# A change to a kernel

A Trainium2 kernel in Tile for eight cores. Each change is traced through the code before it is run; then its result is given, and at the end why.

## The inputs

From the reference program:

~~~python
D_MODEL = 1024
BATCH = 1
SEQ = 512
DEPTH = 1
N_META = 16
CHUNK = 128
PAD = CHUNK - N_META
RET_HEADS = 4
RET_DK = D_MODEL // RET_HEADS
RET_DV = 2 * RET_DK
SB_HEADS = D_MODEL // 64
SB_DH = 64
D_FF = -(-8 * D_MODEL // (3 * 256)) * 256
ROPE_BASE = 10000.0
NORM_EPS = 1e-6
GN_EPS = 1e-5
PROJ_SPLIT = (
    RET_HEADS * RET_DK,
    RET_HEADS * RET_DK,
    RET_HEADS * RET_DV,
    RET_HEADS * RET_DV,
    SB_HEADS * SB_DH,
    SB_HEADS * SB_DH,
    SB_HEADS * SB_DH,
    D_MODEL,
    D_MODEL,
)
PROJ_WIDTH = sum(PROJ_SPLIT)
kernel_name = "hybrid_retention_stickbreaking_block"
_drawn_inputs = setup_float32
def setup_float32(seed: int = 0) -> dict:
    key = jax.random.key(0)
    ks = jax.random.split(key, 12)
    f32 = jnp.float32
    nrm = lambda k, shape, fan: jax.random.normal(k, shape, f32) * (fan ** -0.5)
    gain = lambda k: 1.0 + 0.02 * jax.random.normal(k, (DEPTH, D_MODEL), f32)
    return {
        "x": jax.random.normal(ks[0], (BATCH, SEQ, D_MODEL), f32),
        "meta_tokens": jax.random.normal(ks[1], (N_META, D_MODEL), f32),
        "w_in": nrm(ks[2], (DEPTH, D_MODEL, PROJ_WIDTH), D_MODEL),
        "w_ret_out": nrm(ks[3], (DEPTH, RET_HEADS * RET_DV, D_MODEL), RET_HEADS * RET_DV),
        "w_sb_out": nrm(ks[4], (DEPTH, SB_HEADS * SB_DH, D_MODEL), SB_HEADS * SB_DH),
        "w_out": nrm(ks[5], (DEPTH, D_MODEL, D_MODEL), D_MODEL),
        "w_ffn_in": nrm(ks[6], (DEPTH, D_MODEL, 2 * D_FF), D_MODEL),
        "w_ffn_out": nrm(ks[7], (DEPTH, D_FF, D_MODEL), D_FF),
        "norm_mix_pre": gain(ks[8]),
        "norm_mix_post": gain(ks[9]),
        "norm_ffn_pre": gain(ks[10]),
        "norm_ffn_post": gain(ks[11]),
    }
def setup_float32(seed=0):
    import zlib
    import numpy as np
    out = dict(_drawn_inputs(seed))
    spreads = {}
    factors = {'norm_mix_post': 3.466, 'norm_ffn_pre': 3.518, 'norm_ffn_post': 4.904}
    for name, (base, spread) in spreads.items():
        noise = np.random.default_rng([zlib.crc32(name.encode()), seed]).standard_normal(out[name].shape)
        drawn = base * np.exp(spread * noise) if base else spread * noise
        out[name] = __import__('jax').numpy.asarray(drawn.astype(out[name].dtype))
    for name, factor in factors.items():
        out[name] = (out[name] * factor).astype(out[name].dtype)
    return out
def setup_inputs():
    return {k: jnp.asarray(v).astype(jnp.bfloat16) for k, v in setup_float32(0).items()}
~~~

## The kernel

This version passes the check below.

~~~python
import numpy as np
import ml_dtypes
from concourse import mybir, bass
AF = mybir.ActivationFunctionType
ALU = mybir.AluOpType
BF = mybir.dt.bfloat16
F32 = mybir.dt.float32
ALL = [list(range(8))]
NEG = -1.0e30
def input_shard_spec():
    return {}
def _tables():
    bf = ml_dtypes.bfloat16
    half = 128
    inv = 10000.0 ** (-np.arange(half, dtype=np.float64) / half)
    pos = np.concatenate([np.arange(512) + 16, np.arange(16)]).astype(np.float64)
    ang = inv[:, None] * pos[None, :]
    rot = np.concatenate([np.cos(ang), np.sin(ang)], axis=1)
    decay = np.zeros((4, 128, 1024))
    s = np.arange(128)[:, None].astype(np.float64)
    t = np.arange(512)[None, :].astype(np.float64)
    for h in range(4):
        lg = np.log1p(-(2.0 ** (-5.0 - h)))
        decay[h, :, :512] = np.where(t >= s, np.exp(lg * np.maximum(t - s, 0)), 0.0) / 16.0
        decay[h, :16, 512:] = np.exp(lg * (16 + t - s[:16])) / 16.0
    i = np.arange(128)
    ident = np.eye(128)
    tri = -(i[:, None] >= i[None, :]).astype(np.float64)
    ones = -np.ones((128, 128))
    mask = np.where(i[:, None] >= i[None, :], NEG, 0.0)
    pair = (i[:, None] % 64 == i[None, :] % 64).astype(np.float64)
    seg = lambda n: np.concatenate([np.full((n, 16), v) for v in (1, 0, 2, 0)], axis=1)
    trim = np.zeros((128, 64))
    trim[0:16, 0:16] = trim[32:48, 32:48] = tri[:16, :16]
    mats = np.concatenate([ident, tri, ones, mask, trim, -1.0 * (seg(128) == 1), -1.0 * (seg(128) == 2), np.zeros((128, 64)), pair], axis=1)
    return rot.astype(bf), decay.astype(bf), mats.astype(bf)
def kernel(tc, ins, outs):
    nc = tc.nc
    rot_np, decay_np, mats_np = _tables()
    rot_d = nc.inline_tensor(rot_np, name="rot_tab")
    decay_d = nc.inline_tensor(decay_np, name="decay_tab")
    mats_d = nc.inline_tensor(mats_np, name="mats_tab")
    pid = nc.sync.partition_id()
    head = pid // 2
    x, meta = ins["x"], ins["meta_tokens"]
    w_in = ins["w_in"]
    import contextlib
    with contextlib.ExitStack() as es:
        es.enter_context(tc.manual_schedule(engines={mybir.EngineType.PE}))
        pool = es.enter_context(tc.sbuf_pool(name="sb", bufs=1))
        ps = es.enter_context(tc.psum_pool(name="ps", bufs=8))
        tags = {"rn": "w_sq", "th": "w_sq", "u": "w_sk", "sgx": "w_sk", "sgo": "w_sv", "gown": "xm", "gall": "rsb", "ysnd": "rot", "traw": "dec", "tg": "dec", "tall": "junk2", "aall": "w_rv", "w_fo1": "w_ro", "ms_": "sqT", "mg": "skT", "uT": "graw", "xs": "t0", "h2all": "t0", "w_fo2": "w_so", "hnT": "t3", "rall": "t3",
                "w_rk": "t4", "w_fa": "t4", "w_rq": "t5", "w_fb": "t5", "r1": "t6", "tha": "t6", "r2": "t7", "sa": "t7",
                "r3": "t8", "act": "t8", "tmpp1": "ta", "tmpp3": "ta", "krc": "tb", "qrc": "tb",
                "krs": "tc", "qrs": "tc", "kraw": "td", "h1": "td", "qraw": "te", "yall": "te"}
        def T(shape, dt, name):
            return pool.tile(shape, dt, name=name, tag=tags.get(name, name))
        def P(shape=(128, 512), dt=F32):
            return ps.tile(list(shape), dt, name="bank", tag="bank")
        load = nc.sync.dma_start
        def after(ld, other):
            tc.add_manual_dep(ld.ins, other.ins.name, mybir.DependencyInfo(mybir.DependencyClass.Sync, mybir.DependencyReason.DATA), reason="load after exchange")
        mats = T([128, 7, 128], BF, "mats")
        xs = T([128, 4, 1024], BF, "xs")
        load(out=xs[:, 0, :], in_=x[0, 0:128, :])
        nc.scalar.dma_start(out=mats[:], in_=mats_d[:, :].rearrange("p (a b) -> p a b", a=7))
        for c in range(1, 4):
            load(out=xs[:, c, :], in_=x[0, 128 * c:128 * (c + 1), :])
        xm = T([48, 1024], BF, "xm")
        nc.gpsimd.memset(xm[:], 0.0)
        nc.scalar.dma_start(out=xm[0:16, :], in_=meta[:, :])
        nc.scalar.dma_start(out=xm[32:48, :], in_=meta[:, :])
        ident, tri, nones, mask = (mats[:, i, :] for i in range(4))
        trim = mats[:64, 4, 0:64]
        nonem = (mats[:, 4, 64:128], mats[:, 5, 0:64])
        gpre = T([128, 8], BF, "gpre")
        nc.scalar.dma_start(out=gpre[:], in_=ins["norm_mix_pre"][0, :].rearrange("(k p) -> p k", p=128))
        def wload(name, col0, n, mult):
            t = T([128, 8, n], BF, name)
            load(out=t[:], in_=w_in[0, :, bass.ds(mult * n + col0, n)].rearrange("(k p) c -> p k c", p=128))
            return t
        w_sq = wload("w_sq", 6144, 128, pid)
        w_sk = wload("w_sk", 7168, 128, pid)
        w_sv = wload("w_sv", 8192, 128, pid)
        w_rk = wload("w_rk", 1024, 256, head)
        w_rq = wload("w_rq", 0, 256, head)
        rot = T([128, 2, 528], BF, "rot")
        load(out=rot[:], in_=rot_d[:, :].rearrange("p (a t) -> p a t", a=2))
        w_rv = wload("w_rv", 2048, 256, pid)
        dec = T([128, 2, 512], BF, "dec")
        load(out=dec[:], in_=decay_d[bass.ds(head, 1), :, :].rearrange("o p (a t) -> p (o a) t", a=2))
        w_rg = wload("w_rg", 4096, 256, pid)
        w_ga = wload("w_ga", 9216, 128, pid)
        w_gb = wload("w_gb", 10240, 128, pid)
        xo = T([128, 512], BF, "xo")
        gmp = T([128, 512], BF, "gmp")
        gfp = T([128, 512], BF, "gfp")
        for h in range(2):
            load(out=xo[64 * h:64 * h + 64, :], in_=x[0, bass.ds(pid * 64, 64), 512 * h:512 * h + 512])
            load(out=gmp[64 * h:64 * h + 64, :], in_=ins["norm_mix_post"][0:1, 512 * h:512 * h + 512].to_broadcast([64, 512]))
            load(out=gfp[64 * h:64 * h + 64, :], in_=ins["norm_ffn_post"][0:1, 512 * h:512 * h + 512].to_broadcast([64, 512]))
        gffn = T([128, 8], BF, "gffn")
        load(out=gffn[:], in_=ins["norm_ffn_pre"][0, :].rearrange("(k p) -> p k", p=128))
        w_so = T([128, 8, 1024], BF, "w_so")
        load(out=w_so[:], in_=ins["w_sb_out"][0].rearrange("(k p) c -> p k c", p=128))
        w_ro = T([128, 16, 1024], BF, "w_ro")
        for a in range(2):
            load(out=w_ro[:, 8 * a:8 * a + 8, :], in_=ins["w_ret_out"][0, 1024 * a:1024 * a + 1024, :].rearrange("(k p) c -> p k c", p=128))
        w_o = T([128, 8, 1024], BF, "w_o")
        load(out=w_o[:], in_=ins["w_out"][0, :, :].rearrange("(k p) c -> p k c", p=128))
        nhalf = T([128, 8], F32, "nhalf")
        nc.gpsimd.memset(nhalf[:], -0.5)
        hnT = T([128, 8, 560], BF, "hnT")
        junk = T([128, 1024], BF, "junk")
        junk2 = T([128, 1024], BF, "junk2")
        gpf = T([128, 8], F32, "gpf")
        nc.vector.tensor_copy(gpf[:], gpre[:])
        ssq = T([128, 5], F32, "ssq")
        nc.gpsimd.memset(ssq[:], 1.0)
        identf = T([128, 128], F32, "identf")
        pairm = T([128, 128], F32, "pairm")
        pts = [P((128, 2, 512), BF) for _ in range(4)]
        ptm = P((128, 8, 48), BF)
        def square(eng, src, p, c):
            if eng == "a":
                nc.scalar.activation(junk[:p], src, AF.Square, accum_out=ssq[:p, c:c + 1])
            else:
                nc.vector.scalar_tensor_tensor(junk2[:p], src, 1.0, src, op0=ALU.mult, op1=ALU.mult, accum_out=ssq[:p, c:c + 1])
        for c in range(4):
            for k in range(8):
                nc.tensor.transpose(pts[k // 2][:, k % 2, 128 * c:128 * c + 128], xs[:, c, 128 * k:128 * k + 128], ident)
        for k in range(8):
            nc.tensor.transpose(ptm[:, k, :], xm[:, 128 * k:128 * k + 128], ident[:48, :48])
        square("a", xs[:, 0, :], 128, 0)
        square("d", xs[:, 1, :], 128, 1)
        square("a", xs[:, 2, :], 128, 2)
        for k in range(8):
            if k % 2 == 0:
                nc.scalar.activation(hnT[:, k, 0:512], pts[k // 2][:, k % 2, :], AF.Copy, scale=gpf[:, k:k + 1])
            else:
                nc.vector.tensor_scalar(hnT[:, k, 0:512], pts[k // 2][:, k % 2, :], gpf[:, k:k + 1], None, op0=ALU.mult)
        square("d", xs[:, 3, :], 128, 3)
        square("a", xm[:], 48, 4)
        nc.vector.tensor_tensor(hnT[:, :, 512:560], ptm[:], gpre[:].unsqueeze(2).to_broadcast([128, 8, 48]), op=ALU.mult)
        nc.gpsimd.tensor_copy(identf[:], ident)
        nc.gpsimd.tensor_copy(pairm[:], mats[:, 6, :])
        ms5 = T([128, 5], F32, "ms5")
        rs5 = T([128, 5], F32, "rs5")
        rsq = T([128, 5], F32, "rsq")
        nc.vector.tensor_scalar(ms5[:], ssq[:], 1.0 / 1024, 1e-6, op0=ALU.mult, op1=ALU.add)
        nc.gpsimd.tensor_tensor(rs5[:], ms5[:], nhalf[:, 0:5], op=ALU.pow)
        def projT(w, lo, with_meta=False):
            b = P()
            for k in range(8):
                nc.tensor.matmul(b[:], lhsT=w[:, k, lo:lo + 128], rhs=hnT[:, k, 0:512], start=k == 0, stop=k == 7)
            m = None
            if with_meta:
                m = P((128, 16))
                for k in range(8):
                    nc.tensor.matmul(m[:], lhsT=w[:, k, lo:lo + 128], rhs=hnT[:, k, 512:528], start=k == 0, stop=k == 7)
            return b, m
        def vproj(w, n, mm):
            per = 512 // n
            out = []
            for g in range(4 // per):
                b = P((128, per, n))
                for i in range(per):
                    c = g * per + i
                    for k in range(8):
                        nc.tensor.matmul(b[:, i, :], lhsT=hnT[:, k, 128 * c:128 * c + 128], rhs=w[:, k, :], start=k == 0, stop=k == 7)
                out.append(b)
            m = P((mm, n))
            for k in range(8):
                nc.tensor.matmul(m[:], lhsT=hnT[:, k, 512:512 + mm], rhs=w[:, k, :], start=k == 0, stop=k == 7)
            return out, m
        def pairproj(wa, wb):
            out = []
            for g in range(2):
                b = P((128, 4, 128))
                for i in range(4):
                    t0 = 64 * (4 * g + i)
                    for k in range(8):
                        for a, w in ((0, wa), (1, wb)):
                            nc.tensor.matmul(b[64 * a:64 * a + 64, i, :], lhsT=hnT[:, k, t0:t0 + 64], rhs=w(k), start=k == 0, stop=k == 7)
                out.append(b)
            return out
        def exchange(dst, src):
            with tc.collective(replica_groups=ALL, shared_outs=[dst[:]], sems=1) as cc:
                i = cc.remote_dma_broadcast_einops(dst[:], src[:], remote_sem=cc.sems[0], rearrange="R p S f -> S p R f")
                cc.wait_inc(cc.sems[0], i, acquire=[dst[:]])
                return cc.last_trigger
        bq, _ = projT(w_sq, 0)
        rsb = T([128, 512], F32, "rsb")
        br = P()
        bk, m = projT(w_sk, 0, True)
        for c in range(4):
            nc.tensor.matmul(br[:, 128 * c:128 * c + 128], lhsT=rs5[:, c:c + 1].to_broadcast([128, 128]), rhs=identf[:], start=True, stop=True)
        brm = P((128, 16))
        nc.tensor.matmul(brm[:], lhsT=rs5[:16, 4:5].to_broadcast([16, 128]), rhs=identf[:16, :16], start=True, stop=True)
        nc.scalar.activation(rsb[:], br[:], AF.Copy)
        rsbm = T([128, 16], F32, "rsbm")
        nc.scalar.activation(rsbm[:], brm[:], AF.Copy)
        nc.vector.tensor_tensor(rsq[:], rs5[:], rs5[:], op=ALU.mult)
        sqT = T([128, 512], BF, "sqT")
        nc.vector.scalar_tensor_tensor(sqT[:], bq[:], 0.125, rsb[:], op0=ALU.mult, op1=ALU.mult)
        skT = T([128, 512], BF, "skT")
        nc.vector.tensor_tensor(skT[:], bk[:], rsb[:], op=ALU.mult)
        skm = T([128, 64], BF, "skm")
        nc.gpsimd.memset(skm[:], 0.0)
        for h in range(2):
            nc.vector.tensor_tensor(skm[64 * h:64 * h + 64, 32 * h:32 * h + 16], m[64 * h:64 * h + 64, :], rsbm[64 * h:64 * h + 64, :], op=ALU.mult)
        sv = T([128, 5, 128], BF, "sv")
        nc.gpsimd.memset(sv[:, 0, :], 0.0)
        (bv,), m = vproj(w_sv, 128, 48)
        for c in range(4):
            nc.vector.tensor_scalar(sv[:, 1 + c, :], bv[:, c, :], rs5[:, c:c + 1], None, op0=ALU.mult)
        for h in range(2):
            nc.vector.tensor_scalar(sv[32 * h:32 * h + 16, 0, 64 * h:64 * h + 64], m[32 * h:32 * h + 16, 64 * h:64 * h + 64], rs5[32 * h:32 * h + 16, 4:5], None, op0=ALU.mult)
        def q0(j):
            return max(j - 1, 0) * 128
        def nrow(j):
            return 16 if j == 0 else 128
        banks = [[(0, 1, 0)], [(1, 1, 0)], [(0, 2, 0), (0, 4, 384)], [(1, 2, 0), (1, 4, 384)], [(0, 3, 0)], [(1, 3, 0)]]
        where = {(h, j): (i, lo) for i, bk in enumerate(banks) for h, j, lo in bk}
        wide = [512, 512, 512, 512, 256, 256]
        spaT = T([128, 14, 512], BF, "spaT")
        sp, aT = spaT[:, 0:7, :], spaT[:, 7:14, :]
        def view(t, h, j, lo, hi):
            i, c = where[h, j]
            return t[:, i, c + lo - q0(j):c + hi - q0(j)]
        def zmm(group, tiles, final):
            todo = [(t, e) for t, i in zip(tiles, group) for e in banks[i]]
            todo.sort(key=lambda te: te[1][2])
            for t, (h, j, lo) in todo:
                n = 512 - q0(j)
                k0 = 128 * (j - 1)
                nc.tensor.matmul(t[:, lo:lo + n], lhsT=skT[64 * h:64 * h + 64, k0:k0 + 128], rhs=sqT[64 * h:64 * h + 64, q0(j):512], start=lo == 0, stop=False)
            for t, (h, j, lo) in todo:
                nc.tensor.matmul(t[:, lo:lo + 128], lhsT=ident, rhs=mask, start=False, stop=final and (lo > 0 or j != 2))
        def soft(group):
            tiles = [P() for _ in group]
            zmm(group, tiles, True)
            for t, i in zip(tiles, group):
                nc.scalar.activation(sp[:, i, 0:wide[i]], t[:, 0:wide[i]], AF.Softplus)
        def zmeta(stop):
            t = P()
            nc.tensor.matmul(t[:64, :], lhsT=skm[:], rhs=sqT[:], start=True, stop=stop)
            return t
        soft((0, 1))
        soft((2, 3))
        soft((4, 5))
        t = zmeta(True)
        nc.scalar.activation(sp[:64, 6, :], t[:64, :], AF.Softplus)
        r3 = T([128, 2, 512], BF, "r3")
        r2 = T([128, 2, 512], BF, "r2")
        r1 = T([128, 2, 512], BF, "r1")
        for h in range(2):
            for dst, j, src in ((r3, 3, None), (r2, 2, r3), (r1, 1, r2)):
                a0, a1 = q0(j), q0(j) + 128
                nc.gpsimd.tensor_copy(dst[:, h, a0:a1], view(sp, h, j, a0, a1))
                other = view(sp, h, 4, 384, 512) if src is None else src[:, h, a1:512]
                nc.vector.tensor_tensor(dst[:, h, a1:512], view(sp, h, j, a1, 512), other, op=ALU.add)
        def attn(group):
            tiles = [P() for _ in group]
            zmm(group, tiles, False)
            for t, i in zip(tiles, group):
                for h, j, lo in banks[i]:
                    n = 512 - q0(j)
                    nc.tensor.matmul(t[:, lo:lo + n], lhsT=tri, rhs=sp[:, i, lo:lo + n], start=False, stop=j == 4)
                    if j < 4:
                        src, t0 = {1: (r2, 128), 2: (r3, 256), 3: (None, 384)}[j]
                        rhs = view(sp, h, 4, 384, 512) if src is None else src[:, h, t0:512]
                        nc.tensor.matmul(t[:, lo + t0 - q0(j):lo + n], lhsT=nones, rhs=rhs, start=False, stop=j != 2)
                nc.scalar.activation(aT[:, i, 0:wide[i]], t[:, 0:wide[i]], AF.Exp)
        def attn_meta():
            t = zmeta(False)
            nc.tensor.matmul(t[:64, :], lhsT=trim, rhs=sp[:64, 6, :], start=False, stop=False)
            for h in range(2):
                nc.tensor.matmul(t[:64, :], lhsT=nonem[h], rhs=r1[:, h, :], start=False, stop=h == 1)
            nc.scalar.activation(aT[:64, 6, :], t[:64, :], AF.Exp)
        kraw = T([128, 2, 528], BF, "kraw")
        qraw = T([128, 2, 512], BF, "qraw")
        def rkp(i):
            b, m = projT(w_rk, 128 * i, True)
            nc.scalar.activation(kraw[:, i, 0:512], b[:], AF.Copy)
            nc.vector.tensor_copy(kraw[:, i, 512:528], m[:])
        def rqp(i):
            b, _ = projT(w_rq, 128 * i)
            nc.scalar.activation(qraw[:, i, :], b[:], AF.Copy)
        def rotate(raw, n, name):
            tcos = T([128, 2, n], BF, name + "c")
            tsin = T([128, 2, n], BF, name + "s")
            o = T([128, 2, n], BF, name)
            nc.vector.tensor_tensor(tcos[:], raw[:], rot[:, 0:1, 0:n].to_broadcast([128, 2, n]), op=ALU.mult)
            nc.vector.tensor_tensor(tsin[:], raw[:], rot[:, 1:2, 0:n].to_broadcast([128, 2, n]), op=ALU.mult)
            nc.vector.tensor_tensor(o[:, 0, :], tcos[:, 0, :], tsin[:, 1, :], op=ALU.subtract)
            nc.vector.tensor_tensor(o[:, 1, :], tcos[:, 1, :], tsin[:, 0, :], op=ALU.add)
            return o
        rkp(0)
        rkp(1)
        attn((0, 1))
        kr = rotate(kraw, 528, "kr")
        rqp(0)
        attn((2, 3))
        rqp(1)
        attn((4, 5))
        attn_meta()
        qr = rotate(qraw, 512, "qr")
        sso = T([128, 1], F32, "sso")
        mso = T([128, 1], F32, "mso")
        rso = T([128, 1], F32, "rso")
        r2o = T([128, 1], F32, "r2o")
        rho = T([128, 1], F32, "rho")
        c4o = T([128, 1], F32, "c4o")
        nc.vector.scalar_tensor_tensor(junk2[:, 0:512], xo[:], 1.0, xo[:], op0=ALU.mult, op1=ALU.mult, accum_out=sso[:])
        bo = P((128, 1))
        nc.tensor.matmul(bo[:], lhsT=pairm[:], rhs=sso[:], start=True, stop=True)
        nc.vector.tensor_scalar(mso[:], bo[:], 1.0 / 1024, 1e-6, op0=ALU.mult, op1=ALU.add)
        nc.gpsimd.tensor_tensor(rso[:], mso[:], nhalf[:, 0:1], op=ALU.pow)
        nc.vector.tensor_tensor(r2o[:], rso[:], rso[:], op=ALU.mult)
        nc.vector.tensor_scalar(rho[:], rso[:], 0.5, None, op0=ALU.mult)
        nc.vector.tensor_scalar(c4o[:], r2o[:], 4.0, None, op0=ALU.mult)
        rv = T([128, 5, 256], BF, "rv")
        bvs, m = vproj(w_rv, 256, 16)
        for g in range(2):
            nc.vector.tensor_copy(rv[:, 1 + 2 * g:3 + 2 * g, :], bvs[g][:])
        nc.vector.tensor_copy(rv[:16, 0, :], m[:])
        yb = P()
        nc.tensor.matmul(yb[:], lhsT=sv[:64, 0, :], rhs=aT[:64, 6, :], start=True, stop=False)
        for j in (1, 2, 3, 4):
            for h in range(2):
                nc.tensor.matmul(yb[64 * h:64 * h + 64, q0(j):512], lhsT=sv[:, j, 64 * h:64 * h + 64],
                                 rhs=view(aT, h, j, q0(j), 512), start=False, stop=j == 4)
        ysT = T([128, 512], BF, "ysT")
        nc.vector.tensor_copy(ysT[:], yb[:])
        ysall = T([128, 8, 64], BF, "ysall")
        exchange(ysall, ysT[:].rearrange("p (s f) -> p s f", s=8))
        graw = T([128, 8, 128], BF, "graw")
        for g, b in enumerate(pairproj(lambda k: w_rg[:, k, 0:128], lambda k: w_rg[:, k, 128:256])):
            nc.scalar.activation(graw[:, 4 * g:4 * g + 4, :], b[:], AF.Copy)
        gall = T([128, 8, 128], BF, "gall")
        exchange(gall, graw)
        slot = {0: (0, 0), 1: (1, 0), 2: (2, 0), 4: (2, 384), 3: (3, 0)}
        sc = T([128, 4, 512], BF, "sc")
        for bk in range(4):
            bank = P()
            for j in (jj for jj in (0, 1, 2, 4, 3) if slot[jj][0] == bk):
                lo, n, r = slot[j][1], 512 - q0(j), nrow(j)
                k0 = 512 if j == 0 else 128 * (j - 1)
                for i in range(2):
                    nc.tensor.matmul(bank[:r, lo:lo + n], lhsT=kr[:, i, k0:k0 + r], rhs=qr[:, i, q0(j):512], start=i == 0, stop=i == 1)
            for j in (jj for jj in (0, 1, 2, 4, 3) if slot[jj][0] == bk):
                lo, n, r = slot[j][1], 512 - q0(j), nrow(j)
                d = dec[:16, 1, :] if j == 0 else dec[:, 0, 0:n]
                nc.vector.scalar_tensor_tensor(sc[:r, bk, lo:lo + n], bank[:r, lo:lo + n], rsq[:r, (j + 4) % 5:(j + 4) % 5 + 1], d, op0=ALU.mult, op1=ALU.mult)
        ysnd = T([128, 8, 66], F32, "ysnd")
        ysv = ysnd[:].rearrange("p s f -> p (s f)").bitcast(BF).rearrange("p (s f) -> p s f", s=8)
        for g in range(2):
            bank = P((128, 4, 128))
            for ii in range(4):
                b8 = 4 * g + ii
                last = b8 // 2 + 1
                for j in range(last + 1):
                    r = nrow(j)
                    lo = slot[j][1] + 64 * b8 - q0(j)
                    for e in range(2):
                        nc.tensor.matmul(bank[64 * e:64 * e + 64, ii, :], lhsT=sc[:r, slot[j][0], lo:lo + 64], rhs=rv[:r, j, 128 * e:128 * e + 128], start=j == 0, stop=j == last)
                st = ysnd[:, b8, 64:66]
                nc.vector.tensor_scalar(ysv[:, b8, 0:128], bank[:, ii, :], 1.0, 0.0, op0=ALU.mult, op1=ALU.add, accum_out=st[:, 0:1])
                nc.scalar.activation(junk[:, 0:128], bank[:, ii, :], AF.Square, accum_out=st[:, 1:2])
        yall = T([128, 8, 66], F32, "yall")
        yav = yall[:].rearrange("p s f -> p (s f)").bitcast(BF).rearrange("p (s f) -> p s f", s=8)
        y_sent = exchange(yall, ysnd)
        w_fa = T([128, 8, 352], BF, "w_fa")
        after(load(out=w_fa[:], in_=ins["w_ffn_in"][0, :, bass.ds(pid * 352, 352)].rearrange("(k p) c -> p k c", p=128)), y_sent)
        w_fb = T([128, 8, 352], BF, "w_fb")
        after(load(out=w_fb[:], in_=ins["w_ffn_in"][0, :, bass.ds(pid * 352 + 2816, 352)].rearrange("(k p) c -> p k c", p=128)), y_sent)
        w_fo = []
        wf = ins["w_ffn_out"][0].rearrange("(r q) c -> q r c", q=352)
        th = T([128, 8, 128], BF, "th")
        sgx = T([128, 8, 128], BF, "sgx")
        sgo = T([128, 8, 128], BF, "sgo")
        nc.scalar.activation(th[:], gall[:], AF.Tanh, scale=rho[:, 0:1])
        nc.vector.tensor_scalar(sgx[:], gall[:], r2o[:, 0:1], None, op0=ALU.mult)
        nc.vector.scalar_tensor_tensor(sgo[:], th[:], 1.0, sgx[:], op0=ALU.add, op1=ALU.mult)
        traw = T([128, 8, 128], BF, "traw")
        for g, b in enumerate(pairproj(lambda k: w_ga[:, k, :], lambda k: w_gb[:, k, :])):
            nc.scalar.activation(traw[:, 4 * g:4 * g + 4, :], b[:], AF.Copy)
        tall = T([128, 8, 128], BF, "tall")
        t_sent = exchange(tall, traw)
        gown = T([128, 2, 4, 128], BF, "gown")
        nc.scalar.dma_start(out=gown[64:128, 0], in_=tall[0:64, 4:8, :])
        nc.scalar.dma_start(out=gown[0:64, 1], in_=tall[64:128, 0:4, :])
        nc.gpsimd.tensor_copy(gown[0:64, 0], tall[0:64, 0:4, :])
        nc.gpsimd.tensor_copy(gown[64:128, 1], tall[64:128, 4:8, :])
        w_fo.append(T([128, 8, 1024], BF, "w_fo0"))
        after(load(out=w_fo[0][:], in_=wf[0:128]), t_sent)
        bst = P((128, 4, 2))
        stv = yall[:, :, 64:66]
        for q in range(2):
            nc.tensor.matmul(bst[:], lhsT=pairm[:], rhs=stv.rearrange("p (h q) f -> p q h f", q=2)[:, q], start=q == 0, stop=q == 1)
        mv = T([128, 4, 2], F32, "mv")
        m2 = T([128, 4], F32, "m2")
        var = T([128, 4], F32, "var")
        v4 = T([128, 4], F32, "v4")
        rs4 = T([128, 4], F32, "rs4")
        nc.vector.tensor_scalar(mv[:], bst[:], 1.0 / 512, None, op0=ALU.mult)
        nc.vector.tensor_tensor(m2[:], mv[:, :, 0], mv[:, :, 0], op=ALU.mult)
        nc.vector.tensor_tensor(var[:], mv[:, :, 1], m2[:], op=ALU.subtract)
        nc.vector.tensor_scalar(var[:], var[:], 0.0, None, op0=ALU.max)
        nc.vector.tensor_scalar(v4[:], var[:], c4o[:, 0:1], 4e-5, op0=ALU.mult, op1=ALU.add)
        nc.gpsimd.tensor_tensor(rs4[:], v4[:], nhalf[:, 0:4], op=ALU.pow)
        bs = P()
        for r in range(8):
            for h in range(2):
                nc.tensor.matmul(bs[64 * h:64 * h + 64, :], lhsT=ysall[:, r, :], rhs=w_so[:, r, 512 * h:512 * h + 512], start=r == 0, stop=r == 7)
        rn = T([128, 8, 128], BF, "rn")
        u = T([128, 8, 128], BF, "u")
        pt = P((128, 8, 128), BF)
        uT = T([128, 8, 128], BF, "uT")
        for h in range(4):
            nc.vector.tensor_scalar(rn[:, 2 * h:2 * h + 2, :], yav[:, 2 * h:2 * h + 2, 0:128], mv[:, h, 0:1], rs4[:, h:h + 1], op0=ALU.subtract, op1=ALU.mult)
            nc.vector.tensor_tensor(u[:, 2 * h:2 * h + 2, :], rn[:, 2 * h:2 * h + 2, :], sgo[:, 2 * h:2 * h + 2, :], op=ALU.mult)
            for r in (2 * h, 2 * h + 1):
                nc.tensor.transpose(pt[:, r, :], u[:, r, :], ident)
            if h == 1:
                nc.scalar.activation(uT[:, 0:4, :], pt[:, 0:4, :], AF.Copy)
        nc.vector.tensor_copy(uT[:, 4:8, :], pt[:, 4:8, :])
        tg = T([128, 2, 512], BF, "tg")
        nc.scalar.activation(tg[:], gown[:].rearrange("p a r f -> p a (r f)"), AF.Tanh, scale=rho[:, 0:1])
        ms_ = T([128, 512], BF, "ms_")
        nc.vector.scalar_tensor_tensor(ms_[:], tg[:, 1, :], 1.0, bs[:], op0=ALU.add, op1=ALU.mult)
        br = P()
        for k in range(16):
            for h in range(2):
                nc.tensor.matmul(br[64 * h:64 * h + 64, :], lhsT=uT[:, k // 2, 64 * (k % 2):64 * (k % 2) + 64], rhs=w_ro[:, k, 512 * h:512 * h + 512], start=k == 0, stop=k == 15)
        mr_ = T([128, 512], BF, "mr_")
        mg = T([128, 512], BF, "mg")
        nc.vector.scalar_tensor_tensor(mr_[:], tg[:, 0, :], 1.0, br[:], op0=ALU.add, op1=ALU.mult)
        nc.vector.tensor_tensor(mg[:], mr_[:], ms_[:], op=ALU.add)
        pt = P((128, 4, 128), BF)
        for j in range(4):
            nc.tensor.transpose(pt[:, j, :], mg[:, 128 * j:128 * j + 128], ident)
        mT = T([128, 4, 128], BF, "mT")
        nc.vector.tensor_copy(mT[:], pt[:])
        def pair_rstd(src, eps, tag):
            ss = T([128, 1], F32, "ss" + tag)
            ms = T([128, 1], F32, "mm" + tag)
            rs = T([128, 1], F32, "rs" + tag)
            nc.scalar.activation(junk[:, :512], src, AF.Square, accum_out=ss[:])
            b = P((128, 1))
            nc.tensor.matmul(b[:], lhsT=pairm[:], rhs=ss[:], start=True, stop=True)
            nc.vector.tensor_scalar(ms[:], b[:], 1.0 / 1024, eps, op0=ALU.mult, op1=ALU.add)
            nc.gpsimd.tensor_tensor(rs[:], ms[:], nhalf[:, 0:1], op=ALU.pow)
            return rs
        def post(src, g, resid, out, tag):
            tmp = T([128, 512], F32, "tmp" + tag)
            rs = pair_rstd(src, 4e-6, tag)
            nc.vector.scalar_tensor_tensor(tmp[:], src, rs[:, 0:1], g, op0=ALU.mult, op1=ALU.mult)
            nc.vector.tensor_tensor(out, tmp[:], resid, op=ALU.add)
        bm = P()
        for r in range(8):
            for h in range(2):
                nc.tensor.matmul(bm[64 * h:64 * h + 64, :], lhsT=mT[:, r % 4, 64 * (r // 4):64 * (r // 4) + 64], rhs=w_o[:, r, 512 * h:512 * h + 512], start=r == 0, stop=r == 7)
        h1 = T([128, 512], F32, "h1")
        post(bm[:], gmp[:], xo[:], h1[:], "p1")
        rs2 = pair_rstd(h1[:], 1e-6, "p2")
        hn2 = T([128, 512], BF, "hn2")
        nc.vector.tensor_scalar(hn2[:], h1[:], rs2[:, 0:1], None, op0=ALU.mult)
        pt = P((128, 4, 128), BF)
        for j in range(4):
            nc.tensor.transpose(pt[:, j, :], hn2[:, 128 * j:128 * j + 128], ident)
        h2T = T([128, 2, 4, 64], BF, "h2T")
        nc.vector.tensor_tensor(h2T[:].rearrange("p h j t -> p j h t"), pt[:].rearrange("p j (h t) -> p j h t", h=2),
                                gffn[:].rearrange("p (h j) -> p j h", h=2).unsqueeze(3).to_broadcast([128, 4, 2, 64]), op=ALU.mult)
        h2all = T([128, 8, 8, 64], BF, "h2all")
        with tc.collective(replica_groups=ALL, shared_outs=[h2all[:]], sems=1) as cc:
            i = cc.remote_dma_broadcast_einops(h2all[:], h2T[:].rearrange("p h j t -> p (h j) t"), remote_sem=cc.sems[0], repeat="R p k f -> S p R k f")
            cc.wait_inc(cc.sems[0], i, acquire=[h2all[:]])
            h2_sent = cc.last_trigger
        w_fo.append(T([128, 8, 1024], BF, "w_fo1"))
        after(load(out=w_fo[1][:], in_=wf[128:256]), h2_sent)
        w_fo.append(T([128, 8, 1024], BF, "w_fo2"))
        after(load(out=w_fo[2][:96], in_=wf[256:352]), h2_sent)
        act = T([128, 3, 512], BF, "act")
        tha = T([128, 3, 512], BF, "tha")
        sa = T([128, 3, 512], BF, "sa")
        nc.gpsimd.memset(act[96:128, 2, :], 0.0)
        for b3 in range(3):
            n = 128 if b3 < 2 else 96
            ba = P()
            bb = P()
            for w, b in ((w_fa, ba), (w_fb, bb)):
                for k in range(8):
                    nc.tensor.matmul(b[:n, :], lhsT=w[:, k, 128 * b3:128 * b3 + n], rhs=h2all[:, :, k, :], start=k == 0, stop=k == 7)
            nc.scalar.activation(tha[:n, b3, :], ba[:n, :], AF.Tanh, scale=0.5)
            nc.vector.scalar_tensor_tensor(sa[:n, b3, :], tha[:n, b3, :], 1.0, ba[:n, :], op0=ALU.add, op1=ALU.mult)
            nc.vector.tensor_tensor(act[:n, b3, :], sa[:n, b3, :], bb[:n, :], op=ALU.mult)
        aall = T([128, 8, 3, 64], BF, "aall")
        with tc.collective(replica_groups=ALL, shared_outs=[aall[:]], sems=1) as cc:
            i = cc.remote_dma_broadcast_einops(aall[:], act[:].rearrange("p b (s f) -> p b s f", s=8), remote_sem=cc.sems[0], rearrange="R p b S f -> S p R b f")
            cc.wait_inc(cc.sems[0], i, acquire=[aall[:]])
        bf_ = P()
        for b3 in range(3):
            n = 128 if b3 < 2 else 96
            for r in range(8):
                for h in range(2):
                    nc.tensor.matmul(bf_[64 * h:64 * h + 64, :], lhsT=aall[:n, r, b3, :], rhs=w_fo[b3][:n, r, 512 * h:512 * h + 512],
                                     start=r == 0 and b3 == 0, stop=r == 7 and b3 == 2)
        res = T([128, 512], BF, "res")
        post(bf_[:], gfp[:], h1[:], res[:], "p3")
        rall = T([128, 8, 512], BF, "rall")
        with tc.collective(replica_groups=ALL, shared_outs=[rall[:]], sems=1) as cc:
            i = cc.remote_dma_broadcast_einops(rall[:], res[:], remote_sem=cc.sems[0], repeat="R p f -> S p R f")
            cc.wait_inc(cc.sems[0], i, acquire=[rall[:]])
        ov = outs[0][0].rearrange("(r t) (h c) -> h t r c", t=64, h=2)
        for h in range(2):
            (nc.sync if h == 0 else nc.scalar).dma_start(out=ov[h], in_=rall[64 * h:64 * h + 64, :, :])
~~~

## The check

Each version is built for the chip and then run in the instruction-level simulator with its race detector on. The run must end, and the outputs must be finite and agree with the reference within bounds. A version can fail by a data race, a semaphore race, a deadlock, NaN or inf, wrong values, a read of memory that it has not written, or a refusal by the build. The simulator fills memory that was never written with NaN and refuses most reads of bytes that still belong to an earlier tile. Tile gives a tile its slot at its first write; tiles of one tag take their slots in the order in which the code first writes them, while other ready work may be reordered; a deadlock over slots is found when the kernel is built. The race detector takes semaphore waits and drains, with what follows from them, as order. Queue order serves between TensorE's matmuls and transposes, except in the row-tile case below; on another engine it does not order a compute instruction's write after an earlier compute instruction's read, whatever the distance. It also counts as data races, when nothing orders them, two engines on one PSUM bank and 32-partition quadrant, reads included; two matmuls from different row tiles of one tiling mode into one bank and quadrant; and two Pool instructions in which different Q7 cores both read or both write the same 16 partitions, the cores being counted from each operand's start partition. A wait on an engine's compute instruction covers its earlier compute instructions. Most reads of SBUF or PSUM bytes last written under another tensor's name are refused, padding included.

## Change 1, to the kernel above

~~~diff
--- before.py
+++ after.py
@@ -46,13 +46,13 @@
     w_in = ins["w_in"]
     import contextlib
     with contextlib.ExitStack() as es:
-        es.enter_context(tc.manual_schedule(engines={mybir.EngineType.PE}))
+        es.enter_context(tc.manual_schedule(engines={mybir.EngineType.PE, mybir.EngineType.Activation, mybir.EngineType.DVE, mybir.EngineType.Pool}))
         pool = es.enter_context(tc.sbuf_pool(name="sb", bufs=1))
         ps = es.enter_context(tc.psum_pool(name="ps", bufs=8))
-        tags = {"rn": "w_sq", "th": "w_sq", "u": "w_sk", "sgx": "w_sk", "sgo": "w_sv", "gown": "xm", "gall": "rsb", "ysnd": "rot", "traw": "dec", "tg": "dec", "tall": "junk2", "aall": "w_rv", "w_fo1": "w_ro", "ms_": "sqT", "mg": "skT", "uT": "graw", "xs": "t0", "h2all": "t0", "w_fo2": "w_so", "hnT": "t3", "rall": "t3",
+        tags = {"rn": "w_sq", "th": "w_sq", "u": "w_sk", "sgx": "w_sk", "sgo": "w_sv", "gown": "xm", "qraw": "rsb", "hn2": "ysT", "res": "ysT", "h2T": "skT", "ysnd": "rot", "traw": "dec", "tg": "dec", "aall": "w_rv", "w_fo1": "w_ro", "ms_": "sqT", "mg": "skT", "uT": "graw", "xs": "t0", "h2all": "t0", "w_fo2": "w_so", "hnT": "t3", "rall": "t3",
                 "w_rk": "t4", "w_fa": "t4", "w_rq": "t5", "w_fb": "t5", "r1": "t6", "tha": "t6", "r2": "t7", "sa": "t7",
-                "r3": "t8", "act": "t8", "tmpp1": "ta", "tmpp3": "ta", "krc": "tb", "qrc": "tb",
-                "krs": "tc", "qrs": "tc", "kraw": "td", "h1": "td", "qraw": "te", "yall": "te"}
+                "r3": "t8", "act": "t8", "tmpp1": "junk2", "tmpp3": "junk2", "krc": "tb", "qrc": "tb",
+                "krs": "tc", "qrs": "tc", "kraw": "td", "h1": "td", "zz": "zz"}
         def T(shape, dt, name):
             return pool.tile(shape, dt, name=name, tag=tags.get(name, name))
         def P(shape=(128, 512), dt=F32):
@@ -115,6 +115,9 @@
         junk2 = T([128, 1024], BF, "junk2")
         gpf = T([128, 8], F32, "gpf")
         nc.vector.tensor_copy(gpf[:], gpre[:])
+        tiny = T([128, 1], F32, "tiny")
+        nc.gpsimd.memset(tiny[:], 0.0)
+        nc.scalar.activation(tiny[:], tiny[:], AF.Softplus)
         ssq = T([128, 5], F32, "ssq")
         nc.gpsimd.memset(ssq[:], 1.0)
         identf = T([128, 128], F32, "identf")
@@ -184,11 +187,17 @@
                             nc.tensor.matmul(b[64 * a:64 * a + 64, i, :], lhsT=hnT[:, k, t0:t0 + 64], rhs=w(k), start=k == 0, stop=k == 7)
                 out.append(b)
             return out
-        def exchange(dst, src):
-            with tc.collective(replica_groups=ALL, shared_outs=[dst[:]], sems=1) as cc:
-                i = cc.remote_dma_broadcast_einops(dst[:], src[:], remote_sem=cc.sems[0], rearrange="R p S f -> S p R f")
-                cc.wait_inc(cc.sems[0], i, acquire=[dst[:]])
-                return cc.last_trigger
+        def exchange(cc, n, dst, src, **pattern):
+            i = cc.remote_dma_broadcast_einops(dst[:], src, remote_sem=cc.sems[n], **pattern)
+            cc.wait_inc(cc.sems[n], i, acquire=[dst[:]])
+            return cc.last_trigger
+        A2A = dict(rearrange="R p S f -> S p R f")
+        ysall = T([128, 8, 64], BF, "ysall")
+        gall = T([128, 8, 128], BF, "gall")
+        yall = T([128, 8, 66], F32, "yall")
+        tall = T([128, 8, 128], BF, "tall")
+        cm1 = tc.collective(replica_groups=ALL, shared_outs=[ysall[:], gall[:], yall[:], tall[:]], sems=4)
+        cc1 = cm1.__enter__()
         bq, _ = projT(w_sq, 0)
         rsb = T([128, 512], F32, "rsb")
         br = P()
@@ -251,13 +260,14 @@
         soft((4, 5))
         t = zmeta(True)
         nc.scalar.activation(sp[:64, 6, :], t[:64, :], AF.Softplus)
+        nc.scalar.activation(tiny[:], tiny[:], AF.Exp)
         r3 = T([128, 2, 512], BF, "r3")
         r2 = T([128, 2, 512], BF, "r2")
         r1 = T([128, 2, 512], BF, "r1")
         for h in range(2):
             for dst, j, src in ((r3, 3, None), (r2, 2, r3), (r1, 1, r2)):
                 a0, a1 = q0(j), q0(j) + 128
-                nc.gpsimd.tensor_copy(dst[:, h, a0:a1], view(sp, h, j, a0, a1))
+                nc.vector.tensor_copy(dst[:, h, a0:a1], view(sp, h, j, a0, a1))
                 other = view(sp, h, 4, 384, 512) if src is None else src[:, h, a1:512]
                 nc.vector.tensor_tensor(dst[:, h, a1:512], view(sp, h, j, a1, 512), other, op=ALU.add)
         def attn(group):
@@ -333,13 +343,14 @@
                                  rhs=view(aT, h, j, q0(j), 512), start=False, stop=j == 4)
         ysT = T([128, 512], BF, "ysT")
         nc.vector.tensor_copy(ysT[:], yb[:])
-        ysall = T([128, 8, 64], BF, "ysall")
-        exchange(ysall, ysT[:].rearrange("p (s f) -> p s f", s=8))
+        exchange(cc1, 0, ysall, ysT[:].rearrange("p (s f) -> p s f", s=8), **A2A)
         graw = T([128, 8, 128], BF, "graw")
         for g, b in enumerate(pairproj(lambda k: w_rg[:, k, 0:128], lambda k: w_rg[:, k, 128:256])):
             nc.scalar.activation(graw[:, 4 * g:4 * g + 4, :], b[:], AF.Copy)
-        gall = T([128, 8, 128], BF, "gall")
-        exchange(gall, graw)
+        exchange(cc1, 1, gall, graw[:], **A2A)
+        th = T([128, 8, 128], BF, "th")
+        sgx = T([128, 8, 128], BF, "sgx")
+        sgo = T([128, 8, 128], BF, "sgo")
         slot = {0: (0, 0), 1: (1, 0), 2: (2, 0), 4: (2, 384), 3: (3, 0)}
         sc = T([128, 4, 512], BF, "sc")
         for bk in range(4):
@@ -355,44 +366,40 @@
                 nc.vector.scalar_tensor_tensor(sc[:r, bk, lo:lo + n], bank[:r, lo:lo + n], rsq[:r, (j + 4) % 5:(j + 4) % 5 + 1], d, op0=ALU.mult, op1=ALU.mult)
         ysnd = T([128, 8, 66], F32, "ysnd")
         ysv = ysnd[:].rearrange("p s f -> p (s f)").bitcast(BF).rearrange("p (s f) -> p s f", s=8)
-        for g in range(2):
-            bank = P((128, 4, 128))
-            for ii in range(4):
-                b8 = 4 * g + ii
+        for g in range(4):
+            bank = P((128, 2, 128))
+            for ii in range(2):
+                b8 = 2 * g + ii
                 last = b8 // 2 + 1
                 for j in range(last + 1):
                     r = nrow(j)
                     lo = slot[j][1] + 64 * b8 - q0(j)
                     for e in range(2):
                         nc.tensor.matmul(bank[64 * e:64 * e + 64, ii, :], lhsT=sc[:r, slot[j][0], lo:lo + 64], rhs=rv[:r, j, 128 * e:128 * e + 128], start=j == 0, stop=j == last)
+            for ii in range(2):
+                b8 = 2 * g + ii
                 st = ysnd[:, b8, 64:66]
                 nc.vector.tensor_scalar(ysv[:, b8, 0:128], bank[:, ii, :], 1.0, 0.0, op0=ALU.mult, op1=ALU.add, accum_out=st[:, 0:1])
                 nc.scalar.activation(junk[:, 0:128], bank[:, ii, :], AF.Square, accum_out=st[:, 1:2])
-        yall = T([128, 8, 66], F32, "yall")
         yav = yall[:].rearrange("p s f -> p (s f)").bitcast(BF).rearrange("p (s f) -> p s f", s=8)
-        y_sent = exchange(yall, ysnd)
+        y_sent = exchange(cc1, 2, yall, ysnd[:], **A2A)
         w_fa = T([128, 8, 352], BF, "w_fa")
         after(load(out=w_fa[:], in_=ins["w_ffn_in"][0, :, bass.ds(pid * 352, 352)].rearrange("(k p) c -> p k c", p=128)), y_sent)
         w_fb = T([128, 8, 352], BF, "w_fb")
         after(load(out=w_fb[:], in_=ins["w_ffn_in"][0, :, bass.ds(pid * 352 + 2816, 352)].rearrange("(k p) c -> p k c", p=128)), y_sent)
         w_fo = []
         wf = ins["w_ffn_out"][0].rearrange("(r q) c -> q r c", q=352)
-        th = T([128, 8, 128], BF, "th")
-        sgx = T([128, 8, 128], BF, "sgx")
-        sgo = T([128, 8, 128], BF, "sgo")
         nc.scalar.activation(th[:], gall[:], AF.Tanh, scale=rho[:, 0:1])
         nc.vector.tensor_scalar(sgx[:], gall[:], r2o[:, 0:1], None, op0=ALU.mult)
         nc.vector.scalar_tensor_tensor(sgo[:], th[:], 1.0, sgx[:], op0=ALU.add, op1=ALU.mult)
         traw = T([128, 8, 128], BF, "traw")
         for g, b in enumerate(pairproj(lambda k: w_ga[:, k, :], lambda k: w_gb[:, k, :])):
             nc.scalar.activation(traw[:, 4 * g:4 * g + 4, :], b[:], AF.Copy)
-        tall = T([128, 8, 128], BF, "tall")
-        t_sent = exchange(tall, traw)
+        t_sent = exchange(cc1, 3, tall, traw[:], **A2A)
+        cm1.__exit__(None, None, None)
         gown = T([128, 2, 4, 128], BF, "gown")
-        nc.scalar.dma_start(out=gown[64:128, 0], in_=tall[0:64, 4:8, :])
-        nc.scalar.dma_start(out=gown[0:64, 1], in_=tall[64:128, 0:4, :])
-        nc.gpsimd.tensor_copy(gown[0:64, 0], tall[0:64, 0:4, :])
-        nc.gpsimd.tensor_copy(gown[64:128, 1], tall[64:128, 4:8, :])
+        load(out=gown[64:128, 0], in_=tall[0:64, 4:8, :])
+        load(out=gown[0:64, 1], in_=tall[64:128, 0:4, :])
         w_fo.append(T([128, 8, 1024], BF, "w_fo0"))
         after(load(out=w_fo[0][:], in_=wf[0:128]), t_sent)
         bst = P((128, 4, 2))
@@ -410,6 +417,13 @@
         nc.vector.tensor_scalar(var[:], var[:], 0.0, None, op0=ALU.max)
         nc.vector.tensor_scalar(v4[:], var[:], c4o[:, 0:1], 4e-5, op0=ALU.mult, op1=ALU.add)
         nc.gpsimd.tensor_tensor(rs4[:], v4[:], nhalf[:, 0:4], op=ALU.pow)
+        nc.gpsimd.tensor_copy(gown[0:64, 0], tall[0:64, 0:4, :])
+        nc.gpsimd.tensor_copy(gown[64:128, 1], tall[64:128, 4:8, :])
+        h2all = T([128, 8, 8, 64], BF, "h2all")
+        aall = T([128, 8, 3, 64], BF, "aall")
+        rall = T([128, 8, 512], BF, "rall")
+        cm2 = tc.collective(replica_groups=ALL, shared_outs=[h2all[:], aall[:], rall[:]], sems=3)
+        cc2 = cm2.__enter__()
         bs = P()
         for r in range(8):
             for h in range(2):
@@ -473,11 +487,7 @@
         h2T = T([128, 2, 4, 64], BF, "h2T")
         nc.vector.tensor_tensor(h2T[:].rearrange("p h j t -> p j h t"), pt[:].rearrange("p j (h t) -> p j h t", h=2),
                                 gffn[:].rearrange("p (h j) -> p j h", h=2).unsqueeze(3).to_broadcast([128, 4, 2, 64]), op=ALU.mult)
-        h2all = T([128, 8, 8, 64], BF, "h2all")
-        with tc.collective(replica_groups=ALL, shared_outs=[h2all[:]], sems=1) as cc:
-            i = cc.remote_dma_broadcast_einops(h2all[:], h2T[:].rearrange("p h j t -> p (h j) t"), remote_sem=cc.sems[0], repeat="R p k f -> S p R k f")
-            cc.wait_inc(cc.sems[0], i, acquire=[h2all[:]])
-            h2_sent = cc.last_trigger
+        h2_sent = exchange(cc2, 0, h2all, h2T[:].rearrange("p h j t -> p (h j) t"), repeat="R p k f -> S p R k f")
         w_fo.append(T([128, 8, 1024], BF, "w_fo1"))
         after(load(out=w_fo[1][:], in_=wf[128:256]), h2_sent)
         w_fo.append(T([128, 8, 1024], BF, "w_fo2"))
@@ -496,10 +506,7 @@
             nc.scalar.activation(tha[:n, b3, :], ba[:n, :], AF.Tanh, scale=0.5)
             nc.vector.scalar_tensor_tensor(sa[:n, b3, :], tha[:n, b3, :], 1.0, ba[:n, :], op0=ALU.add, op1=ALU.mult)
             nc.vector.tensor_tensor(act[:n, b3, :], sa[:n, b3, :], bb[:n, :], op=ALU.mult)
-        aall = T([128, 8, 3, 64], BF, "aall")
-        with tc.collective(replica_groups=ALL, shared_outs=[aall[:]], sems=1) as cc:
-            i = cc.remote_dma_broadcast_einops(aall[:], act[:].rearrange("p b (s f) -> p b s f", s=8), remote_sem=cc.sems[0], rearrange="R p b S f -> S p R b f")
-            cc.wait_inc(cc.sems[0], i, acquire=[aall[:]])
+        exchange(cc2, 1, aall, act[:].rearrange("p b (s f) -> p b s f", s=8), rearrange="R p b S f -> S p R b f")
         bf_ = P()
         for b3 in range(3):
             n = 128 if b3 < 2 else 96
@@ -509,10 +516,8 @@
                                      start=r == 0 and b3 == 0, stop=r == 7 and b3 == 2)
         res = T([128, 512], BF, "res")
         post(bf_[:], gfp[:], h1[:], res[:], "p3")
-        rall = T([128, 8, 512], BF, "rall")
-        with tc.collective(replica_groups=ALL, shared_outs=[rall[:]], sems=1) as cc:
-            i = cc.remote_dma_broadcast_einops(rall[:], res[:], remote_sem=cc.sems[0], repeat="R p f -> S p R f")
-            cc.wait_inc(cc.sems[0], i, acquire=[rall[:]])
+        exchange(cc2, 2, rall, res[:], repeat="R p f -> S p R f")
+        cm2.__exit__(None, None, None)
         ov = outs[0][0].rearrange("(r t) (h c) -> h t r c", t=64, h=2)
         for h in range(2):
             (nc.sync if h == 0 else nc.scalar).dma_start(out=ov[h], in_=rall[64 * h:64 * h + 64, :, :])
~~~

### Trace

1. Hunks in order.
   - `manual_schedule` now also takes Activation, DVE and Pool.
   - Tags: `qraw` to `rsb`; `hn2` and `res` to `ysT`; `h2T` to `skT`; `tmpp1` and `tmpp3` to `junk2`; `gall`, `tall` and `yall` to tags of their own.
   - New `tiny` [128,1] F32 with a Pool memset, a Softplus and later an Exp.
   - `exchange` takes an open collective and a semaphore index. `cm1` opens before `bq` with four shared outputs and four semaphores.
   - The r3/r2/r1 copies move from Pool to DVE.
   - Exchanges 0 to 3 use `cc1`. The `th`, `sgx` and `sgo` handles move up.
   - Retention output: four banks of (128,2,128) in place of two of (128,4,128).
   - `gown` DMAs move to sync; its Pool copies move behind `rs4`.
   - `cm2` opens before `bs` with `h2all`, `aall`, `rall` and three semaphores; it closes after the last exchange.

2. Can fixed program order on four engines form a cycle? Every printed data dependence points back in program order, so only a slot can point forward. That needs a tile first written, in code order, before the last reader of the tile it replaces.

3. PSUM, eight banks.
   - Start: `pts` (4) and `ptm` make 5, all read by the `hnT` writes before `bq`.
   - Next: `bq`, `bk`, `m`, `br`, `brm` make 5. Their readers (`rsb`, `rsbm`, `sqT`, `skT`, `skm`) precede `vproj(w_sv…)`, which takes 2.
   - Middle: `vproj(w_rv…)` takes 3, `yb` 1, `pairproj` 2.
   - Late: `bs`, `pt` and `br` are 3 live. In the FFN loop `ba` and `bb` are 2 per trip.
   - No point in the code has nine live banks whose readers come later, so this source of a cycle is absent.

4. SBUF tags by first write.
   - `rsb`: `rsb` is last read by `skT`; `qraw` is first written in `rqp(0)`. 2048 bytes each.
   - `junk2`: last read or written at `sso`; `tmpp1` comes in `post(bm…)`, and `tmpp3` after `h1` has consumed `tmpp1`.
   - `ysT`: read by exchange 0. `hn2` is written after `cm1.__exit__` and read by four transposes before `res`.
   - `skT`: last read by `zmm` in `attn`; `mg` is read by transposes before `h2T`.
   - `w_sq`: `w_sq`, `th`, `rn`; `th` is last read at `sgo`, before `rn`. Moving the T() call changes nothing, since the slot comes with the write.
   - `w_sk`: `sgx` is consumed at `sgo`, before `u`.
   Each chain runs forward.

5. Shared outputs: are their bytes free when peers may write? The four of `cm1` have unshared tags. For `cm2`, `h2all` replaces `xs` (last read by the squares), `aall` replaces `w_rv` (last read in `vproj(w_rv…)`), and `rall` replaces `hnT`, last read by the `w_ga`/`w_gb` pairproj, which is before `cm2.__enter__`. Could a fast core write `rall` while a slow one still projects? The ready signal covers all three outputs at entry, and the slots have to be released by then. How the builder ties the signal to the release is not printed; in code order every old reader is already behind it.

6. Semaphores. `cc.sems[n]` gets one broadcast and one wait each: n = 0,1,2,3 in `cc1` and 0,1,2 in `cc2`. No index repeats inside a collective, so increments of different exchanges cannot fill one another's wait. Is a first use of `sems[0]` in `cc2` mixed with `cc1`? The contexts are separate, one after the other, and allocation is the builder's. `last_trigger` is read right after each broadcast, so `y_sent` names exchange 2, `t_sent` exchange 3 and `h2_sent` the h2 broadcast.

7. Across cores: if Pool carries triggers and waits in order, it meets exchange 0, wait 0, exchange 1, wait 1 and so on, identically on every core. Trigger 1 needs `graw`, from ACT and PE, which do not depend on wait 0: `ysall` is first read at `bs`. Trigger 3 needs `traw`, behind `th` on ACT, and `th` needs `gall` from exchange 1. All of these precede, so no loop closes. The `rso` pow stands on Pool before exchange 0 and needs `bo` and `mso`, both earlier.

8. Sources still being sent when overwritten: `ysT` by `hn2`, `graw` by `uT`, `traw` by `tg`. All three overwrites come after `cm1.__exit__`. `h2T`, `act` and `res` are not replaced inside `cm2`. Nothing is overwritten while its own collective is open.

9. Reads inside the still open `cm1`: `th` and `sgx` read `gall`. The line `cc.wait_inc(cc.sems[n], i, acquire=[dst[:]])` has acquired `gall` by then, so it is both written and ordered. `tall`, `yall` statistics and `ysall` are read after the exit.

10. Retention output, run by hand. g=0: b8=0,1, last=1. g=1: b8=2,3, last=2. g=3: b8=6,7, last=4. `lo` for b8=7, j=4 is 384+448-384=448, columns 448 to 511 of `sc` bank 2, written with n=128 from 384. `start` at j=0 clears bits over the bank in quadrants of e; block ii=0 is closed when ii=1 starts, and only bits clear, so its data stay. The e=0 and e=1 groups lie in different quadrants. All eight b8 are covered, 128 bf16 plus two F32 each.

11. DVE and ACT both read that bank (`tensor_scalar`, `Square`). That would be a collision if unordered. Semaphores still come from Tile's bank tracking, which serialises same-bank pairs of two engines; the fixed order changes only the sequence. PE now fills the next bank without touching this one.

12. `tiny`: the memset precedes Softplus, giving 0.693; Exp gives 2.0. Finite and never used. Both table functions are also used elsewhere, and the Trainium skill's "ScalarE: Activation LUTs" says a back-end pass puts in the load a function needs, so warming only moves a load.

13. r3/r2/r1 on DVE: bf16 SBUF to SBUF, start partition 0 everywhere. r3 for h=0: the copy covers 256:384, the add 384:512. r2 reads r3 at 256:512, both parts written. r1 reads r2 at 128:512. The same-engine read after write needs a semaphore ("VectorE: DVE Perf Modes" in the Trainium skill), and Tile tracks such pairs. Two-input adds start in the same quadrant, so the hang clause is not met.

14. `gown`: four regions ([0:64,0], [64:128,0], [0:64,1], [64:128,1]) are written, two by sync DMA and two by Pool, before `tg`. The slot is `xm`, long dead. The Pool copy starting at 64 counts its cores from 64. Does it share 16 partitions with the copy at 0? No: 0..63 against 64..127 on both source and destination. Its new neighbour `rs4` spans 128 partitions, where core 4 serves 64..79 while core 0 of the second copy does. `rs4` touches `v4`, `nhalf` and `rs4`; the copy touches `tall` and `gown`. No bytes are common.

15. The `act[96:128, 2, :]` memset in slot t8 formerly followed Pool writes of `r3`; those are now DVE's, whose release Tile must wait on. The order through PE reads in `attn` is long past.

16. Space: gall +2048, tall +2048; ta -2048, hn2 -1024, res -1024, h2T -1024; `te` (2112) becomes `yall` (2112); `tiny` adds a few bytes. The net is a shrink near 1 KiB.

17. Weighing: no fault follows from a printed line. The riskiest new access is the peers' early right to write `rall` over `hnT`; it closes because the last `hnT` reader, the `w_ga`/`w_gb` pairproj, stands before `cm2.__enter__`, whose `shared_outs` names `rall`. What remains is the builder's handling of long open collectives under manual order, where a deadlock would be the likeliest failure. The forecast is a pass.

Verdict before the run: it passes the check (chance of passing: 77 in 100).

### Result

The version passed the check.

## Why change 1 passed

A near version deadlocked:

~~~text
concourse.bass_interp.DeadlockException: Deadlock detected!
Tile tall_240 (needed by I-242, InstRemoteDMABroadcastHostgenTriggerAnt from kernel.py::200) is waiting for a slot of tag 'junk2' of pool 'sb' (bufs=1); all of that tag's slots are held by junk2_161.
If the tiles on a line above must be live at the same time, raise bufs= for their tag or give some of them another tag.
Core 0, ins I-243, InstRegisterAlu from kernel.py::200 deadlocked waiting for instruction I-242, InstRemoteDMABroadcastHostgenTriggerAnt from kernel.py::200 to start in instruction I-243
[cut]
~~~

From that version to this one:

~~~diff
--- before.py
+++ after.py
@@ -50,8 +50,8 @@
         pool = es.enter_context(tc.sbuf_pool(name="sb", bufs=1))
         ps = es.enter_context(tc.psum_pool(name="ps", bufs=8))
-        tags = {"rn": "w_sq", "th": "w_sq", "u": "w_sk", "sgx": "w_sk", "sgo": "w_sv", "gown": "xm", "gall": "rsb", "ysnd": "rot", "traw": "dec", "tg": "dec", "tall": "junk2", "aall": "w_rv", "w_fo1": "w_ro", "ms_": "sqT", "mg": "skT", "uT": "graw", "xs": "t0", "h2all": "t0", "w_fo2": "w_so", "hnT": "t3", "rall": "t3",
+        tags = {"rn": "w_sq", "th": "w_sq", "u": "w_sk", "sgx": "w_sk", "sgo": "w_sv", "gown": "xm", "qraw": "rsb", "hn2": "ysT", "res": "ysT", "h2T": "skT", "ysnd": "rot", "traw": "dec", "tg": "dec", "aall": "w_rv", "w_fo1": "w_ro", "ms_": "sqT", "mg": "skT", "uT": "graw", "xs": "t0", "h2all": "t0", "w_fo2": "w_so", "hnT": "t3", "rall": "t3",
                 "w_rk": "t4", "w_fa": "t4", "w_rq": "t5", "w_fb": "t5", "r1": "t6", "tha": "t6", "r2": "t7", "sa": "t7",
-                "r3": "t8", "act": "t8", "tmpp1": "ta", "tmpp3": "ta", "krc": "tb", "qrc": "tb",
-                "krs": "tc", "qrs": "tc", "kraw": "td", "h1": "td", "qraw": "te", "yall": "te"}
+                "r3": "t8", "act": "t8", "tmpp1": "junk2", "tmpp3": "junk2", "krc": "tb", "qrc": "tb",
+                "krs": "tc", "qrs": "tc", "kraw": "td", "h1": "td", "zz": "zz"}
         def T(shape, dt, name):
             return pool.tile(shape, dt, name=name, tag=tags.get(name, name))
~~~

The place most easily broken is `cc1 = cm1.__enter__()`, which stands before `bq`. Counting the printed lines from the hunk header puts it at kernel.py::200. The near version's message names that line: I-242 there needs `tall_240`, whose tag `junk2` is held by `junk2_161`.

So the shared outputs need their slots at entry, not when exchange 3 is written. `junk2` is still used much later, in the `scalar_tensor_tensor` that fills `sso`. Its slot cannot be free at entry. I-243 waits for I-242. Likely Pool then never reaches the later `skm` memset, which the DVE writes of `skm` need before `sso`; the message does not print that part.

The passing tags drop `"tall": "junk2"`, so `tall` has a slot of its own. They also drop `"gall": "rsb"` and `"yall": "te"`. Those pairs had the mirrored inversion: `gall` and `yall` would take the slots at entry, and `rsb` and `qraw`, first written after entry and before the last reads of `gall` and `yall`, would wait behind them. No run shows either pair alone failing (not run). `ysall` had its own tag already.

`cm2` may share tags because `xs`, `w_rv` and `hnT` have their last readers before `cm2.__enter__()`. The deciding rule, one slot with `bufs=1` needed at collective entry, comes from the message and the code.

On a chip. No chip run of this version is shown, and a pass in the simulator leaves that open.

The trace in hindsight. Step 5 decided it: "The four of `cm1` have unshared tags", and the three old tiles under `cm2` are read out before its entry. Step 2 set out the slot test. It dated a claim by a tile "first written, in code order", which would have cleared the near version's `tall` too, since exchange 3 follows `sso`; the message places the claim at entry. Step 7 rested on a guess, Pool carrying waits in order; by default `cc.wait_inc` executes nothing and holds no engine. Step 5 left the tie between ready signal and slot release to unprinted lines. The result settles the doubt in step 17 about long open collectives under manual order, for this build and simulator. Step 14 cleared the second `gown` copy against `rs4` because no bytes are common, but the check counts partitions and Q7 cores, so that argument does not clear the pair; the pass does, and what orders the two is not printed. Recounted, the space change of step 16 is 1024 bytes less, plus `tiny`.

To carry over. When a collective is opened earlier and lists several `shared_outs`, check for each that every use of its tag's other tiles lies before the entry or after the buffer's last read. The slot is needed at entry, not at that buffer's own exchange.
